# A change to a kernel

A Trainium2 kernel in Tile. Each change is traced through the code before it is run; then its result is given, and at the end why.

## The inputs

From the reference program:

~~~python
D_MODEL = 1024
BATCH = 1
SEQ = 512
DEPTH = 2
N_A = DEPTH // 2
N_B = DEPTH - N_A
HG_HEADS = 8
HG_EXPAND = 128
HG_FDIM = HG_HEADS * HG_EXPAND
HG_HEAD_V = D_MODEL // HG_HEADS
HG_CHUNK = 64
DA_HEADS = 8
DA_HEAD_DIM = D_MODEL // (2 * DA_HEADS)
DA_V_DIM = 2 * DA_HEAD_DIM
DA_QDIM = DA_HEADS * 2 * DA_HEAD_DIM
DA_VDIM_TOTAL = DA_HEADS * DA_V_DIM
Q_BLOCK = 128
REL_BUCKETS = 32
REL_MAX_DIST = 128
D_FF = 2816
CONV_W = 3
EPS = 1e-6
kernel_name = 'yoco_hgrn2_diffattn_convffn'
_drawn_inputs = setup_inputs
def setup_inputs(seed: int = 0) -> dict:
    key = jax.random.key(seed)
    ks = jax.random.split(key, 22)
    def nrm(k, shape, scale):
        return jax.random.normal(k, shape, jnp.float32) * scale
    def gain(k, shape):
        return 1.0 + nrm(k, shape, 0.02)
    D = D_MODEL
    return {
        'x': nrm(ks[0], (BATCH, SEQ, D), 1.0),
        'a_w_in': nrm(ks[1], (N_A, D, 3 * HG_FDIM + HG_HEADS * HG_HEAD_V), D ** -0.5),
        'a_w_out': nrm(ks[2], (N_A, HG_HEADS * HG_HEAD_V, D), (HG_HEADS * HG_HEAD_V) ** -0.5),
        'a_gnorm': gain(ks[3], (N_A, HG_HEADS * HG_HEAD_V)),
        'a_lb_logits': nrm(ks[4], (N_A + 1, HG_FDIM), 0.5),
        'b_w_q': nrm(ks[5], (N_B, D, DA_QDIM), D ** -0.5),
        'b_w_o': nrm(ks[6], (N_B, DA_VDIM_TOTAL, D), DA_VDIM_TOTAL ** -0.5),
        'b_lam_q1': nrm(ks[7], (N_B, DA_HEAD_DIM), 0.1),
        'b_lam_k1': nrm(ks[8], (N_B, DA_HEAD_DIM), 0.1),
        'b_lam_q2': nrm(ks[9], (N_B, DA_HEAD_DIM), 0.1),
        'b_lam_k2': nrm(ks[10], (N_B, DA_HEAD_DIM), 0.1),
        'b_subln': gain(ks[11], (N_B, DA_V_DIM)),
        'kv_norm': gain(ks[12], (D,)),
        'kv_w': nrm(ks[13], (D, DA_QDIM + DA_VDIM_TOTAL), D ** -0.5),
        'rel_table': nrm(ks[14], (REL_BUCKETS, DA_HEADS), 0.5),
        'norm_mix': gain(ks[15], (DEPTH, D)),
        'norm_ffn': gain(ks[16], (DEPTH, D)),
        'ffn_w_up': nrm(ks[17], (DEPTH, D, 2 * D_FF), D ** -0.5),
        'ffn_conv_w': nrm(ks[18], (DEPTH, CONV_W, 2 * D_FF), CONV_W ** -0.5),
        'ffn_conv_b': nrm(ks[19], (DEPTH, 2 * D_FF), 0.02),
        'ffn_w_down': nrm(ks[20], (DEPTH, D_FF, D), D_FF ** -0.5),
        'final_norm': gain(ks[21], (D,)),
    }
def setup_inputs(seed=0):
    import zlib
    import numpy as np
    out = dict(_drawn_inputs(seed))
    spreads = {}
    factors = {'a_gnorm': 4.178,
     'b_lam_k1': 24.272,
     'b_lam_q2': 21.912,
     'b_lam_k2': 33.955,
     'b_subln': 24.53,
     'kv_norm': 4.083,
     'norm_ffn': 2.907,
     'final_norm': 7.537,
     'b_lam_q1': 8.0,
     'ffn_conv_b': 2.777}
    for name, (base, spread) in spreads.items():
        noise = np.random.default_rng([zlib.crc32(name.encode()), seed]).standard_normal(out[name].shape)
        drawn = base * np.exp(spread * noise) if base else spread * noise
        out[name] = __import__('jax').numpy.asarray(drawn.astype(out[name].dtype))
    for name, factor in factors.items():
        out[name] = (out[name] * factor).astype(out[name].dtype)
    return out
~~~

## The kernel

This version passes the check below. Parts that the changes do not touch are left out, as marked.

~~~python
import math
from contextlib import ExitStack
import numpy as np
import concourse.bass as bass
import concourse.tile as tile
from concourse import mybir
from concourse._compat import with_exitstack
F32 = mybir.dt.float32
F32R = mybir.dt.float32r
I32 = mybir.dt.int32
AF = mybir.ActivationFunctionType
ALU = mybir.AluOpType
AX = mybir.AxisListType
PSUM = bass.MemoryType.PSUM
P = 128
T = 512
D = 1024
KD = D // P
NH = 8
DFF = 2816
KF = DFF // P
EPS = 1e-6
KB, QB = 6, 3
class Trunk:
    def __init__(self, tc, a, o):
        self.tc, self.nc, self.a, self.o = tc, tc.nc, a, o
    def enter(self, ctx):
        tc = self.tc
        self.cp = ctx.enter_context(tc.tile_pool(name="const", bufs=1))
        self.wp = ctx.enter_context(tc.tile_pool(name="weights", bufs=3))
        self.xp = ctx.enter_context(tc.tile_pool(name="xsplit", bufs=2 * KD))
        self.sp = ctx.enter_context(tc.tile_pool(name="small", bufs=2))
        self.dp = ctx.enter_context(tc.tile_pool(name="scratch", bufs=1, space=bass.MemoryType.DRAM))
    def const(self, shape, name, src=None, dt=F32):
        t = self.cp.tile(shape, dt, tag=name, name=name)
        if src is not None:
            self.nc.sync.dma_start(t, src)
        return t
    def split(self, x, hi, lo, gain=None):
        nc = self.nc
        if gain is None:
            i = nc.scalar.copy(hi, x)
            j = nc.vector.tensor_tensor(lo, x, hi.bitcast(F32), ALU.subtract)
        else:
            i = nc.scalar.activation(hi, x, AF.Identity, scale=gain)
            j = nc.vector.scalar_tensor_tensor(lo, x, gain, hi.bitcast(F32), ALU.mult, ALU.subtract)
        self.last = (i.ins, j.ins)
    def x_split(self, n, g, pool=None):
        pool = pool or self.xp
        g = None if g is None else self.gain(g, n)
        hi = pool.tile([P, T], F32R, tag="xs", name=f"xh{n}", bufs=2 * KD)
        lo = pool.tile([P, T], F32R, tag="xs", name=f"xl{n}", bufs=2 * KD)
        self.split(self.x[n], hi, lo, g)
        return hi, lo
    def weights(self, src, width=1024, gain=None, k0=0, cols=P):
        st = self.wp.tile([P, 1024], F32, tag="wst", name="wst", bufs=3)
        self.nc.sync.dma_start(st[:, :width], src)
        return self.weight_parts(st, width, gain, k0, cols)
    def weight_tiles(self):
        return (self.wp.tile([P, 1024], F32R, tag="whi", name="whi"),
                self.wp.tile([P, 1024], F32R, tag="wlo", name="wlo"))
    def weight_parts(self, st, width=1024, gain=None, k0=0, cols=P):
        hi, lo = self.weight_tiles()
        if gain is None:
            self.split(st[:, :width], hi[:, :width], lo[:, :width])
        else:
            for k in range(width // cols):
                c = slice(k * cols, (k + 1) * cols)
                self.split(st[:, c], hi[:, c], lo[:, c], self.gain(gain, k0 + k))
        return hi, lo
    def mm3(self, out, s, m, start, stop):
        mm = self.nc.tensor.matmul
        mm(out, s[0], m[0], start=start, stop=False)
        mm(out, s[0], m[1], start=False, stop=False)
        mm(out, s[1], m[0], start=False, stop=stop)
    def banks(self, ctx, name, **tags):
        self.ps = ctx.enter_context(self.tc.tile_pool(name=f"ps_{name}", bufs=1, space=PSUM, reuse_waits="tile"))
        self.tags = tags
    def bank(self, tag="mm"):
        n, size = self.tags[tag]
        return self.ps.tile([P, size * T], F32, tag=tag, name=tag, bufs=n)
    def proj(self, ps, w, xs, ks, first=0, last=KD - 1):
        hi, lo = w[0], w[1]
        for k in ks:
            j = k - w[2] if len(w) > 2 else k
            c = slice(j * P, (j + 1) * P)
            self.mm3(ps, (hi[:, c], lo[:, c]), xs[k], k == first, k == last)
    def proj_first(self, items, xs, last, between=()):
        for n, (ps, w) in enumerate(items):
            self.proj(ps, w, xs, range(last))
            if n < len(between):
                between[n]()
        for ps, w in items:
            self.proj(ps, w, xs, [last])
    def norm_steps(self, acc, name, tag):
        got = []
        return (lambda: got.append(self.sums(acc, tag)),
                lambda: got.append(self.rstd(got[0], name, tag))), got
    def sq_add(self, acc, x, first):
        nc = self.nc
        if first:
            nc.scalar.activation(acc, x, AF.Square)
        else:
            sq = self.sp.tile([P, T], F32, tag="sq", name="sq", bufs=2)
            nc.scalar.activation(sq, x, AF.Square)
            nc.vector.tensor_tensor(acc, acc, sq, ALU.add)
    def rsqrt(self, out, ms, n):
        v, sp = self.nc.vector, self.sp
        def tmp(dt=F32):
            return sp.tile([P, 4], dt, tag="rs", name="rs", bufs=6)[:, :n]
        i = tmp(I32)
        v.tensor_scalar(i, ms.bitcast(I32), -0.5, float(0x5F3759DF), ALU.mult, ALU.add)
        r = i.bitcast(F32)
        for step in range(3):
            t, u, rn = tmp(), tmp(), out if step == 2 else tmp()
            v.scalar_tensor_tensor(t, r, -0.5, ms, ALU.mult, ALU.mult)
            v.tensor_tensor(u, t, r, ALU.mult)
            v.scalar_tensor_tensor(rn, u, 1.5, r, ALU.add, ALU.mult)
            r = rn
    def sums(self, acc, tag, chunks=range(4)):
        ss = self.bank(tag)
        for c in chunks:
            self.nc.tensor.matmul(ss[:, c:c + 1], acc[:, c * P:(c + 1) * P], self.ones[:, 0:1], start=True, stop=True)
        return ss
    def rstd(self, ss, name, tag, n=D):
        nc, sp = self.nc, self.sp
        ms = sp.tile([P, 4], F32, tag="rms", name=f"rms_{name}")
        nc.vector.tensor_scalar(ms, ss[:, 0:4], 1.0 / n, EPS, ALU.mult, ALU.add)
        rc = sp.tile([P, 4], F32, tag="rcol", name=f"rcol_{name}")
        self.rsqrt(rc, ms, 4)
        dg = sp.tile([P, 4, P], F32, tag="rdiag", name=f"rdiag_{name}", bufs=1)
# ... lines 132 to 135 left out
        rb = sp.tile([P, T], F32, tag="rbc", name=f"rbc_{name}")
        nc.scalar.copy(rb, rb_ps)
        return rb, rc
    def setup(self):
        nc, a = self.nc, self.a
        nc.scalar.preload_act_table_set("sigmoid_and_others")
        self.gains = self.cp.tile([P, 7, KD], F32, tag="gains", name="gains")
        nc.scalar.dma_start(self.gains, a["gains"])
        self.x = [self.const([P, T], f"x{n}") for n in range(KD)]
        self.ones = self.const([P, P], "ones")
        nc.gpsimd.memset(self.ones, 1.0)
    def setup_rest(self):
        nc, a = self.nc, self.a
        pk = self.cp.tile([P, 497], F32, tag="pack", name="pack")
        nc.scalar.dma_start(pk, a["pack"])
        self.ident = pk[:, 0:128]
        self.lbl = pk[:, 128:144].rearrange("p (r h) -> p r h", r=2)
        self.cw = pk[:, 144:408].rearrange("p (l i n) -> p l i n", l=2, i=3)
        self.cb = pk[:, 408:496].rearrange("p (l n) -> p l n", l=2)
        self.subg = pk[:, 496:497]
        self.mask = self.cp.tile([P, 144], I32, tag="mask", name="mask")
        nc.scalar.dma_start(self.mask, a["c_mask"])
    def gain(self, which, n):
        return self.gains[:, which, n:n + 1]
    def hgrn(self, start, xs, acc, on_tile):
        tc, nc, a, sp = self.tc, self.nc, self.a, self.sp
        v, s = nc.vector, nc.scalar
        with ExitStack() as ctx:
            hp = ctx.enter_context(tc.tile_pool(name="hgrn", bufs=1))
# ... lines 165 to 175 left out
            dl = hp.tile([P, NH], F32, tag="dl", name="dl")
            v.tensor_tensor(dl, self.lbl[:, 0], self.lbl[:, 1], ALU.subtract)
            lb = hp.tile([P, NH], F32, tag="lb", name="lb")
            om = hp.tile([P, NH], F32, tag="om", name="om")
            s.activation(lb, dl, AF.Sigmoid)
            s.activation(om, dl, AF.Sigmoid, scale=-1.0)
            scd = [hp.tile([P, 4, P], F32, tag=f"scd{i}", name=f"scd{i}") for i in range(2)]
            sd = [hp.tile([P, 4, 32], F32, tag=f"sd{i}", name=f"sd{i}") for i in range(2)]
            for t in scd + sd:
                nc.gpsimd.memset(t, 0.0)
            oacc = hp.tile([P, T], F32, tag="oacc", name="oacc")
            ys = [(hp.tile([P, T], F32R, tag=f"yh{h}", name=f"yh{h}"),
                   hp.tile([P, T], F32R, tag=f"yl{h}", name=f"yl{h}")) for h in range(NH)]
            def big(tag, name, bufs):
                return hp.tile([P, T], F32, tag=tag, name=name, bufs=bufs)
            def project(n):
                w = self.weights(a["w_fqg"][n])
                ps = self.bank("mm")
                self.proj(ps, w, xs, range(KD))
                return ps
            def values(qt):
                ws = [self.weights(a["w_i"][qt, hf]) for hf in range(2)]
                vt = hp.tile([P, 4, 256], F32, tag="vt", name="vt", bufs=2)
                for j in range(4):
                    ps = self.bank("mm")
                    tk = slice(j * P, (j + 1) * P)
                    for k in range(KD):
                        hi, lo = ws[k // 4]
                        c = slice((k % 4) * 256, (k % 4) * 256 + 256)
                        self.mm3(ps[:, :256], (xs[k][0][:, tk], xs[k][1][:, tk]), (hi[:, c], lo[:, c]),
                                 k == 0, k == KD - 1)
                    s.activation(vt[:, j], ps[:, :256], AF.Identity, scale=rc[:, j:j + 1])
                return vt
            def prep(h, f_ps, q_ps):
# ... lines 210 to 215 left out
                F = big("F", "F", 1)
# ... lines 217 to 223 left out
                r1 = hp.tile([P, 10, P], F32, tag="r1", name="r1", bufs=2)
# ... lines 225 to 232 left out
                suf = hp.tile([P, 2, P], F32, tag="suf", name="suf")
                tot = hp.tile([P, P], F32, tag="tot", name="tot")
# ... lines 235 to 243 left out
                r2 = hp.tile([P, 7, 32, 4], F32, tag="r2", name="r2", bufs=1)
# ... lines 245 to 252 left out
                su2 = hp.tile([P, 2, 32], F32, tag="su2", name="su2")
                tot16 = hp.tile([P, 32], F32, tag="tot16", name="tot16")
# ... lines 255 to 269 left out
                while b < 128:
# ... lines 271 to 279 left out
                    tn = hp.tile([P, n], F32, tag=f"tot{2 * b}", name=f"tot{2 * b}")
# ... lines 281 to 284 left out
            def intra(h, vt, r1, r2, qs, ks, tt):
# ... lines 286 to 300 left out
                for u in range(8):
                    c, g = u // 2, u % 2
                    mm(pb[64 * g:64 * g + 32, 64 + c * 32:96 + c * 32], ks[32][:, 64 * u:64 * u + 32],
                       qs[32][:, 64 * u + 32:64 * u + 64], start=True, stop=True, tile_position=(0, 64 * g))
                for c in range(4):
                    mm(pb[0:64, 192 + c * 64:256 + c * 64], ks[64][:, P * c:P * c + 64],
                       qs[64][:, P * c + 64:P * c + 128], start=True, stop=True, tile_position=(0, 0))
                ch = lambda t, c: t[:, c * P:(c + 1) * P]
                vh = lambda j: vt[:, j, (h % 2) * P:(h % 2 + 1) * P]
                q128, k128 = qs[128], ks[128]
                pk = self.bank("at")
                for c in range(3):
                    nc.tensor.transpose(ch(pk, c), ch(k128, c), self.ident)
                kt = hp.tile([P, 3 * P], F32, tag="kt", name="kt")
                s.copy(kt, pk[:, 0:3 * P])
                pv = self.bank("at")
                for c in range(3):
                    mm(ch(pv, c), ch(kt, c), vh(c), start=True, stop=True)
                S = hp.tile([P, 3, P], F32, tag="S", name="S")
                s.copy(S[:, 0], ch(pv, 0))
                for c in (1, 2):
                    v.scalar_tensor_tensor(S[:, c], S[:, c - 1], tt[:, c:c + 1], ch(pv, c), ALU.mult, ALU.add)
                sdt, sct = sd[h % 2], scd[h % 2]
                pav = pa.rearrange("p (c x) -> p c x", c=4)
# ... lines 325 to 331 left out
                def put(dst, m, src):
                    m = m.unsqueeze(1).broadcast_to([P, 4] + list(m.shape)[1:])
                    v.copy_predicated(dst, m, src)
                put(sdv[:, :, 0:4], m1[:, 0:4], p1[:, :, 0:4])
# ... lines 336 to 338 left out
                for n in range(2):
                    put(sd16[:, :, 1:4, n], m2[:, 0:3, n], p2[:, :, 0:3, n])
                    put(sd16[:, :, 2:4, n], m2[:, 3:5, n], p2[:, :, 3:5, n])
                    put(sd16[:, :, 3, n], m2[:, 5, n], p2[:, :, 5, n])
                m16 = mk[:, 128:144].unsqueeze(1).broadcast_to([P, 4, 16])
                v.copy_predicated(sdt[:, :, 16:32], m16, pb[:, 0:64].rearrange("p (c o) -> p c o", c=4))
                for g in range(4):
                    row = slice(32 * g, 32 * g + 32)
                    s.copy(sct[row, :, 32 * g:32 * g + 32], sdt[row])
                for g in range(2):
                    row = slice(64 * g, 64 * g + 32)
                    s.copy(sct[row, :, 64 * g + 32:64 * g + 64],
                           pb[row, 64:192].rearrange("p (c o) -> p c o", c=4))
                s.copy(sct[0:64, :, 64:128], pb[0:64, 192:448].rearrange("p (c o) -> p c o", c=4))
                po = self.bank("at")
                for j in range(4):
                    mm(ch(po, j), vh(j), sct[:, j], start=True, stop=(j == 0))
                    if j:
                        mm(ch(po, j), S[:, j - 1], ch(q128, j), start=False, stop=True)
                return po
            def gate(h, g_ps):
                ge, sg = big("tmp", "ge", 4), big("tmp", "sg", 4)
                v.tensor_tensor(ge, g_ps, rb, ALU.mult)
                s.activation(sg, ge, AF.Sigmoid)
                gg = big("gg", "gg", 2)
                v.tensor_tensor(gg, ge, sg, ALU.mult)
                return gg
            def keep(h, po):
                o = big("o", "o", 2)
                self.sq_add(oacc, po, h == 0)
                s.copy(o, po)
                return o
            def readout(h, o, gg):
                y = big("tmp", "y", 4)
                v.scalar_tensor_tensor(y, o, self.gain(6, h), gg, ALU.mult, ALU.mult)
                self.split(y, *ys[h])
            vt, pr, o = {}, {}, {}
            for h in range(NH):
                if h:
                    f_ps, q_ps = project(3 * h), project(3 * h + 1)
                pr[h] = prep(h, f_ps, q_ps)
                if h % 2 == 0:
                    vt[h // 2] = values(h // 2)
                if h:
                    o[h - 1] = keep(h - 1, intra(h - 1, vt[(h - 1) // 2], *pr.pop(h - 1)))
                if h > 1:
                    readout(h - 2, o[h - 2], gate(h - 2, project(3 * h - 4)))
                if h == 2:
                    self.bias_vector()
            gg = [gate(h, project(3 * h + 2)) for h in (NH - 2, NH - 1)]
            readout(NH - 2, o[NH - 2], gg[0])
            o[NH - 1] = keep(NH - 1, intra(NH - 1, vt[3], *pr.pop(NH - 1)))
            readout(NH - 1, o[NH - 1], gg[1])
            steps, got = self.norm_steps(oacc, "o", "at")
            self.residual(a["w_ao"], ys, KD, on_tile, lambda: got[1][0], True, between=steps,
                          extra=[self.bank("at") for _ in range(2)])
    def residual(self, w_src, ys, kt, on_tile, rb=None, late=False, extra=(), between=(), final=None):
        v = self.nc.vector
        def finish(n, ps):
            if rb is not None:
                t = self.sp.tile([P, T], F32, tag="res", name="res", bufs=1)
                v.tensor_tensor(t, ps, rb(), ALU.mult)
                v.tensor_tensor(self.x[n], self.x[n], t, ALU.add)
            else:
                v.tensor_tensor(self.x[n], self.x[n], ps, ALU.add)
            on_tile(n)
        n0 = 0
        if late:
            n0 = 3
            banks = (list(extra) + [self.bank() for _ in range(n0)])[:n0]
            items = [(banks[n], self.weights(w_src[n])) for n in range(n0)]
            self.proj_first(items, ys, kt - 1, between)
            for n in range(n0):
                finish(n, items[n][0])
        for n in range(n0, KD):
            if final is not None and n == KD - 1:
                self.last_tile(w_src[n], ys, kt, *final)
                break
            ps = self.bank()
            for k0 in range(0, kt, 8):
                wd = min(8, kt - k0)
                w = self.weights(w_src[n, :, k0 * P:(k0 + wd) * P], wd * P) + (k0,)
                self.proj(ps, w, ys, range(k0, k0 + wd), 0, kt - 1)
            finish(n, ps)
    def last_tile(self, w_src, ys, kt, acc, out):
        nc, v, sp = self.nc, self.nc.vector, self.sp
        ws = []
        for k0 in range(0, kt, 8):
            wd = min(8, kt - k0)
            ws.append(self.weights(w_src[:, k0 * P:(k0 + wd) * P], wd * P))
        x = self.x[KD - 1]
        def product(ps, half, ks):
            t = slice(half * 256, half * 256 + 256)
            for k in ks:
                hi, lo = ws[k // 8]
                c = slice(k % 8 * P, k % 8 * P + P)
                self.mm3(ps[:, :256], (hi[:, c], lo[:, c]), (ys[k][0][:, t], ys[k][1][:, t]), k == 0, k == kt - 1)
        def squares(ps, half):
            t = slice(half * 256, half * 256 + 256)
            v.tensor_tensor(x[:, t], x[:, t], ps[:, :256], ALU.add)
            sq = sp.tile([P, T], F32, tag="sq", name="sq", bufs=2)
            nc.scalar.activation(sq[:, t], x[:, t], AF.Square)
            v.tensor_tensor(acc[:, t], acc[:, t], sq[:, t], ALU.add)
        def factor(half):
            ss = self.sums(acc, "mm", (2 * half, 2 * half + 1))
            ms = sp.tile([P, 4], F32, tag="rms", name="rms_fin")
            v.tensor_scalar(ms[:, :2], ss[:, 2 * half:2 * half + 2], 1.0 / D, EPS, ALU.mult, ALU.add)
            rc = sp.tile([P, 4], F32, tag="rcol", name="rcol_fin")
            self.rsqrt(rc[:, :2], ms[:, :2], 2)
            dg = sp.tile([P, 4, P], F32, tag="rdiag", name="rdiag_fin", bufs=1)
            for c in range(2):
                v.tensor_scalar(dg[:, c], self.ident, rc[:, c:c + 1], None, ALU.mult)
            return dg
        def finish(half, dg):
            t = slice(half * 256, half * 256 + 256)
            rb_ps = self.bank()
            nc.tensor.matmul(rb_ps[:, :256], self.ones, dg[:, 0:2].rearrange("p c t -> p (c t)"), start=True, stop=True)
            rb = sp.tile([P, T], F32, tag="rbc", name="rbc_fin")
            nc.scalar.copy(rb[:, :256], rb_ps[:, :256])
            for n0 in range(0, KD, 2):
                y = self.xp.tile([P, 2, 256], F32, tag="xs", name="fin", bufs=2 * KD)
                for n in (n0, n0 + 1):
                    if n in (3, 6):
                        g = self.xp.tile([P, T], F32, tag="xs", name="fing", bufs=2 * KD)
                        nc.scalar.activation(g[:, :256], self.x[n][:, t], AF.Identity, scale=self.gain(5, n))
                        nc.gpsimd.tensor_tensor(y[:, n - n0], g[:, :256], rb[:, :256], ALU.mult)
                    else:
                        v.scalar_tensor_tensor(y[:, n - n0], self.x[n][:, t], self.gain(5, n), rb_ps[:, :256],
                                               ALU.mult, ALU.mult)
                (nc.sync if n0 % 4 else nc.scalar).dma_start(
                    out[n0:n0 + 2, :, t].rearrange("n p t -> p n t"), y)
        first, second = self.bank(), self.bank()
        product(first, 0, range(kt))
        squares(first, 0)
        product(second, 1, range(8))
        dg = factor(0)
        product(second, 1, range(8, kt))
        finish(0, dg)
        squares(second, 1)
        finish(1, factor(1))
    def ffn(self, layer, xs, acc, on_tile, final=None):
        tc, nc, a = self.tc, self.nc, self.a
        v, s = nc.vector, nc.scalar
        with ExitStack() as ctx:
            fp = ctx.enter_context(tc.tile_pool(name=f"ffn{layer}", bufs=1, reuse_waits="tile"))
            self.banks(ctx, f"ffn{layer}", mm=(8, 1))
            us = [fp.tile([P, T + 2], F32, tag=f"u{i}", name=f"u{i}") for i in range(3)]
            for u in us:
                nc.gpsimd.memset(u[:, 0:2], 0.0)
            hid = [(fp.tile([P, T], F32R, tag=f"hh{j}", name=f"hh{j}"),
                    fp.tile([P, T], F32R, tag=f"hl{j}", name=f"hl{j}")) for j in range(KF)]
            count = 0
            def conv(ps, n):
                nonlocal count
                u = us[count % 3]
                count += 1
                w = lambda i: self.cw[:, layer, i, n:n + 1]
                v.tensor_tensor(u[:, 2:], ps, rb, ALU.mult)
                c = fp.tile([P, T], F32, tag="c", name="c", bufs=3)
                s.activation(c, u[:, 2:], AF.Identity, bias=self.cb[:, layer, n:n + 1], scale=w(2))
                v.scalar_tensor_tensor(c, u[:, 1:T + 1], w(1), c, ALU.mult, ALU.add)
                v.scalar_tensor_tensor(c, u[:, 0:T], w(0), c, ALU.mult, ALU.add)
                return c
            def pair(j, pg, pv):
                cg = conv(pg, j)
                s.activation(cg, cg, AF.Silu)
                cv = conv(pv, KF + j)
                v.tensor_tensor(cv, cv, cg, ALU.mult)
                self.split(cv, *hid[j])
            up = a["w_up"][layer]
            first = [(self.bank("mm"), self.weights(up[n])) for n in range(3)]
            steps, got = self.norm_steps(acc, f"f{layer}", "mm")
            self.proj_first(first, xs, KD - 1, steps)
            rb = got[1][0]
            ps3 = self.bank("mm")
            self.proj(ps3, self.weights(up[3]), xs, range(KD))
            pair(0, first[0][0], first[1][0])
            pair(1, first[2][0], ps3)
            for j in range(2, KF):
                pp = []
                for n in (2 * j, 2 * j + 1):
                    ps = self.bank("mm")
                    self.proj(ps, self.weights(up[n]), xs, range(KD))
                    pp.append(ps)
                pair(j, *pp)
            self.residual(a["w_down"][layer], hid, KF, on_tile, final=final)
    def bias_vector(self):
        nc, a = self.nc, self.a
        tab = self.sp.tile([P, T], F32, tag="sq", name="btab", bufs=2)
        nc.scalar.dma_start(tab[0:32, 0:NH + 384], a["rel"])
        u = self.sp.tile([P, T], F32, tag="sq", name="bvec", bufs=2)
        nc.scalar.dma_start(u[0:NH, 0:384], a["c_neg"])
        ps = self.bank("at")
        nc.tensor.matmul(ps[:NH, :384], tab[0:32, 0:NH], tab[0:32, NH:NH + 384], start=True, stop=True)
        nc.vector.tensor_tensor(u[0:NH, 0:384], u[0:NH, 0:384], ps[:NH, :384], ALU.add)
        self.bdram = self.dp.tile([NH, 384], F32, tag="bdram", name="bdram")
        nc.sync.dma_start(self.bdram, u[0:NH, 0:384])
    def attention(self, xkv, acc, on_tile):
        tc, nc, a = self.tc, self.nc, self.a
        v, s = nc.vector, nc.scalar
        mm = nc.tensor.matmul
        with ExitStack() as ctx:
            ap = ctx.enter_context(tc.tile_pool(name="attn", bufs=2, reuse_waits="tile"))
            self.banks(ctx, "attn", mm=(2, 1), sc=(2, 2), ot=(2, 1))
            anti = ap.tile([P, P], F32, tag="anti", name="anti", bufs=1)
            nc.sync.dma_start(anti, a["c_anti"])
            nb = ap.tile([P, NH, 256], F32, tag="nb", name="nb", bufs=1)
            def bias(h0):
                hk = ap.tile([P, 2, 256], F32, tag="pm", name="hk")
                for i in range(2):
                    row = self.bdram[h0 + i, 0:256]
                    nc.sync.dma_start(hk[:, i], bass.AP(row.tensor, row.offset, [[1, P], [1, 256]]))
                pb = self.bank("ot")
                mm(pb, anti, hk.rearrange("p i x -> p (i x)"), start=True, stop=True)
                s.copy(nb[:, h0:h0 + 2].rearrange("p i x -> p (i x)"), pb)
            def minus_lambda():
                lm = ap.tile([64, 4], F32, tag="lm", name="lm", bufs=1)
                nc.sync.dma_start(lm, a["lam"])
                pr = ap.tile([64, 2], F32, tag="lmp", name="lmp", bufs=1)
                v.tensor_tensor(pr, lm[:, 0:4:2], lm[:, 1:4:2], ALU.mult)
                pl = self.bank("ot")
                mm(pl[:, 0:2], self.ones[0:64, :], pr, start=True, stop=True)
                e = ap.tile([P, 2], F32, tag="lme", name="lme", bufs=1)
                s.activation(e, pl[:, 0:2], AF.Exp)
                d = ap.tile([P, 1], F32, tag="lmd", name="lmd", bufs=1)
                v.tensor_tensor(d, e[:, 1:2], e[:, 0:1], ALU.subtract)
                lam = ap.tile([P, 1], F32, tag="lam", name="lam", bufs=1)
                v.tensor_scalar(lam, d, -LAMBDA_INIT, None, ALU.add)
                return lam
            kq_w = [self.weights(a["w_kq"][n], gain=2 + n) for n in range(2)]
            items = [(self.bank(), w) for w in kq_w]
            steps, got = self.norm_steps(acc, "n1", "ot")
            self.proj_first(items, xkv, KD - 1, steps)
            rb, rc = got[1]
            rbq = ap.tile([P, T], F32, tag="rbq", name="rbq", bufs=1)
            v.tensor_scalar(rbq, rb, -0.125, None, ALU.mult)
            ys = [(ap.tile([P, T], F32R, tag=f"yh{h}", name=f"yh{h}", bufs=1),
                   ap.tile([P, T], F32R, tag=f"yl{h}", name=f"yl{h}", bufs=1)) for h in range(NH)]
            def evac(ps, by):
                t = ap.tile([P, T], F32, tag="kq", name="kq")
                v.tensor_tensor(t, ps, by, ALU.mult)
                return t
            lower, upper = slice(0, 64), slice(64, 128)
            def queries(ps):
                q = evac(ps, rbq)
                t = ap.tile([P, 2, T], F32R, tag="qs", name="qs")
                for c, (own, other) in enumerate(((lower, upper), (upper, lower))):
                    s.copy(t[own, c], q[own])
                    v.tensor_tensor(t[other, c], q[own], t[own, c].bitcast(F32), ALU.subtract)
                return t
            def keys(ps):
                k = evac(ps, rb)
                hi = ap.tile([P, 2, T], F32R, tag="kh", name="kh")
                lo = ap.tile([P, T], F32R, tag="kl", name="kl")
                for c, (own, other) in enumerate(((lower, upper), (upper, lower))):
                    s.copy(hi[own, c], k[own])
                    nc.gpsimd.tensor_copy(hi[other, c], k[own])
                    v.tensor_tensor(lo[own], k[own], hi[own, c].bitcast(F32), ALU.subtract)
                return hi, lo
            def values(qt):
                ws = [self.weights(a["w_v"][qt, hf], gain=2, k0=4 * hf, cols=256) for hf in range(2)]
                vt = ap.tile([P, 4, 256], F32, tag="vt", name="vt")
                for j in range(4):
                    ps = self.bank()
                    tk = slice(j * P, (j + 1) * P)
                    for k in range(KD):
                        hi, lo = ws[k // 4]
                        c = slice((k % 4) * 256, (k % 4) * 256 + 256)
                        self.mm3(ps[:, :256], (xkv[k][0][:, tk], xkv[k][1][:, tk]), (hi[:, c], lo[:, c]),
                                 k == 0, k == KD - 1)
                    s.activation(vt[:, j], ps[:, :256], AF.Identity, scale=rc[:, j:j + 1])
                return vt
            def head(h, kt, qt, vt):
                sums = ap.tile([P, 2, 4], F32, tag="sums", name="sums")
                r0 = ap.tile([P, 4], F32, tag="r0", name="r0")
                po = self.bank("ot")
                ms = ap.tile([P, 4], F32, tag="oms", name="oms")
                for i in range(4):
                    n = (i + 1) * P
                    far = max(0, n - 256)
                    sc = self.bank("sc").rearrange("p (c x) -> p c x", c=2)
                    for c in range(2):
                        row = slice(64 * c, 64 * c + 64)
                        qi = slice(i * P, (i + 1) * P)
                        mm(sc[:, c, :n], qt[:, c, qi], kt[0][:, c, 0:n], start=True, stop=False)
                        mm(sc[:, c, :n], qt[row, c, qi], kt[1][row, 0:n], start=False, stop=True)
                    st = ap.tile([P, 2, 2], F32, tag="stat", name="stat", bufs=4)
                    if far:
                        v.tensor_reduce(st[:, :, 0], sc[:, :, 0:far], AX.X, ALU.min)
                    pt = ap.tile([P, 2, T], F32, tag="p", name="p", bufs=2)
                    for c in range(2):
                        v.tensor_tensor_reduce(sc[:, c, far:n], sc[:, c, far:n], nb[:, h, 256 - n + far:], 1.0,
                                               st[:, c, 0:1] if far else 3e38, ALU.add, ALU.min, st[:, c, 1:2])
                        s.activation(pt[:, c, :n], sc[:, c, :n], AF.Exp, bias=st[:, c, 1:2], scale=-1.0,
                                     accum_out=sums[:, c, i:i + 1])
                    r1 = ap.tile([P, 2], F32, tag="r1", name="r1", bufs=4)
                    v.reciprocal(r1[:, 0:1], sums[:, 1, i:i + 1])
                    v.scalar_tensor_tensor(r1[:, 1:2], sums[:, 0, i:i + 1], r1[:, 0:1], lam, ALU.mult, ALU.mult)
                    at = ap.tile([P, T], F32, tag="pm", name="at")
                    v.scalar_tensor_tensor(at[:, :n], pt[:, 1, :n], r1[:, 1:2], pt[:, 0, :n], ALU.mult, ALU.add)
                    tp = self.bank("ot")
                    for j in range(i + 1):
                        nc.tensor.transpose(tp[:, j * P:(j + 1) * P], at[:, j * P:(j + 1) * P], self.ident)
                    aT = ap.tile([P, T], F32, tag="aT", name="aT")
                    s.copy(aT[:, :n], tp[:, :n])
                    oi = slice(i * P, (i + 1) * P)
                    for j in range(i + 1):
                        mm(po[:, oi], aT[:, j * P:(j + 1) * P],
                           vt[:, j, (h % 2) * P:(h % 2 + 1) * P], start=(j == 0), stop=(j == i))
                    v.reciprocal(r0[:, i:i + 1], sums[:, 0, i:i + 1])
                    sq = self.sp.tile([P, T], F32, tag="sq", name="sq", bufs=2)
                    s.activation(sq[:, :P], po[:, oi], AF.Square, scale=r0[:, i:i + 1], accum_out=ms[:, i:i + 1])
                me = ap.tile([P, 4], F32, tag="ome", name="ome")
                v.tensor_scalar(me, ms, 1.0 / P, EPS, ALU.mult, ALU.add)
                r = ap.tile([P, 4], F32, tag="or", name="or")
                self.rsqrt(r, me, 4)
                v.tensor_tensor(r, r, r0, ALU.mult)
                on = ap.tile([P, T], F32, tag="on", name="on")
                for i in range(4):
                    oi = slice(i * P, (i + 1) * P)
                    s.activation(on[:, oi], po[:, oi], AF.Identity, scale=r[:, i:i + 1])
                tp = self.bank("ot")
                for i in range(4):
                    oi = slice(i * P, (i + 1) * P)
                    nc.tensor.transpose(tp[:, oi], on[:, oi], self.ident)
                self.split(tp, *ys[h], self.subg2)
            for h in range(NH):
                if h:
                    kp = self.bank()
                    self.proj(kp, self.weights(a["w_kq"][2 * h], gain=2), xkv, range(KD))
                    qp = self.bank()
                    self.proj(qp, self.weights(a["w_kq"][2 * h + 1], gain=3), xkv, range(KD))
                else:
                    kp, qp = items[0][0], items[1][0]
                kt, qt = keys(kp), queries(qp)
                if h % 2 == 0:
                    vt = values(h // 2)
                if h == 0:
                    lam = minus_lambda()
                    for h0 in range(0, NH, 2):
                        bias(h0)
                head(h, kt, qt, vt)
            b2 = self.bank("sc")
            self.residual(a["w_o"], ys, KD, on_tile, None, True, extra=[b2[:, 0:T], b2[:, T:2 * T]])
LAMBDA_INIT = 0.8 - 0.6 * math.exp(-0.3 * 1)
def build(tc, a, o, stop=None):
    nc = tc.nc
    with ExitStack() as ctx:
        t = Trunk(tc, a, o)
        t.enter(ctx)
        t.setup()
        def stage(g):
            acc = t.sp.tile([P, T], F32, tag="acc", name="acc")
            xs = []
            def on_tile(n):
                if g is not None:
                    xs.append(t.x_split(n, None if g == "plain" else g))
                t.sq_add(acc, t.x[n], n == 0)
            return xs, acc, on_tile
        xs, acc, _ = stage(0)
        st = [t.wp.tile([P, 1024], F32, tag="wst", name="wst", bufs=3) for _ in range(2)]
        for what, n in (("x", 0), (0, 0), ("x", 1), (1, 0), ("x", 2), ("x", 3), (0, 1), (1, 1),
                        ("x", 4), ("x", 5), ("x", 6), ("x", 7)):
            if what == "x":
                nc.sync.dma_start(t.x[n], a["x_t"][n])
            else:
                c = slice(n * T, (n + 1) * T)
                nc.sync.dma_start(st[what][:, c], a["w_fqg"][what][:, c])
        raw = [t.weight_tiles() for _ in range(2)]
        for n in range(KD):
            xs.append(t.x_split(n, 0))
            if n in (0, 3):
                c = slice(0, T) if n == 0 else slice(T, 2 * T)
                for w, (hi, lo) in zip(st, raw):
                    t.split(w[:, c], hi[:, c], lo[:, c])
        def dump():
            for n in range(KD):
                nc.sync.dma_start(o["out_t"][n], t.x[n])
        nxt = stage(1)
        t.hgrn(raw, xs, acc, nxt[2])
        t.subg2 = t.const([P, 1], "subg2")
        nc.vector.tensor_scalar(t.subg2, t.subg, 1.0 - LAMBDA_INIT, None, ALU.mult)
        if stop == "x1":
            return dump()
        xs, acc, nxt = nxt[0], nxt[1], stage("plain")
        t.ffn(0, xs, acc, nxt[2])
        if stop == "x2":
            return dump()
        xs, acc, nxt = nxt[0], nxt[1], stage(4)
        t.attention(xs, acc, nxt[2])
        if stop == "x3":
            return dump()
        xs, acc, nxt = nxt[0], nxt[1], stage(None)
        t.ffn(1, xs, acc, nxt[2], (nxt[1], o["out_t"]))
def columns(vec):
    return np.ascontiguousarray(vec.reshape(-1, P).T)
def by_tile(w):
    k, n = w.shape
    return np.ascontiguousarray(w.reshape(k // P, P, n // P, P).transpose(2, 1, 0, 3).reshape(n // P, P, k))
def by_quarter(w):
    return np.ascontiguousarray(w.reshape(2, 4, P, 4, 256).transpose(3, 0, 2, 1, 4).reshape(4, 2, P, 1024))
def score_mask():
    s = np.arange(P) % 32
    m = np.zeros((P, 144), np.int32)
    kinds = [("q", 0), ("q", 1), ("q", 2), ("q", 3), (1, 0), (2, 0), (2, 1), (3, 0), (3, 2), (3, 1)]
    for y, (i, g) in enumerate(kinds):
        for n in range(8):
            if i == "q":
                m[:, y * 8 + n] = s == 4 * n + g
            else:
                m[:, y * 8 + n] = s == 4 * n + i - 1 - g
    kinds = [(1, 0), (2, 0), (3, 0), (2, 1), (3, 1), (3, 2)]
    for y, (i, g) in enumerate(kinds):
        for n in range(2):
            m[:, 80 + y * 8 + n * 4:80 + y * 8 + n * 4 + 4] = (s // 4 == 4 * n + i - 1 - g)[:, None]
    m[:, 128:144] = (s < 16)[:, None]
    return m
def t5_buckets():
    edges = [0] + list(range(1, 16))
    rel = 128 - (np.arange(384) - 127)
    bucket = np.where(rel < 16, rel, 0)
# ... lines 760 to 763 left out
    for y in range(384):
        if rel[y] >= 0:
            hot[bucket[y], y] += 1
            hot[31, y] -= 1
    neg = np.broadcast_to(np.where(rel >= 0, 0, -1e30).astype(np.float32), (NH, 384))
    return hot, np.ascontiguousarray(neg)
def pack(i):
    hot, neg = t5_buckets()
    i = {k: np.asarray(v) for k, v in i.items()}
    w_in = i["a_w_in"][0]
    q, f, iv, g = (w_in[:, n * D:(n + 1) * D] for n in range(4))
    fqg = np.stack([by_tile(f), by_tile(q), by_tile(g)], 1).reshape(24, P, D)
    d = {
# ... lines 777 to 793 left out
        "w_v": by_quarter(i["kv_w"][:, D:]),
        "w_o": by_tile(i["b_w_o"][0]),
        "c_neg": neg,
        "c_anti": np.ascontiguousarray(-np.eye(P, dtype=np.float32)[::-1]),
# ... lines 798 to 800 left out
def kernel(**inputs):
# ... lines 802 to 805 left out
    a = {k[3:-5]: nc.dram_tensor(k, v.shape, mybir.dt.from_np(v.dtype), kind="ExternalInput").ap()
         for k, v in arrays.items()}
    out = nc.dram_tensor("out_0_dram", (KD, P, T), F32, kind="ExternalOutput").ap()
# ... lines 809 to 811 left out
    got = np.asarray(r.results[0]["out_0_dram"]).reshape(D, T)
    return np.ascontiguousarray(got.T).reshape(1, T, D)
~~~

## The check

Each version is built for the chip and then run in the instruction-level simulator with its race detector on. The run must end, and the outputs must be finite and agree with the reference within bounds. A version can fail by a data race, a semaphore race, a deadlock, NaN or inf, wrong values, a read of memory that it has not written, or a refusal by the build. The simulator fills memory that was never written with NaN and refuses most reads of bytes that still belong to an earlier tile. Tile gives a tile its slot at its first write; tiles of one tag take their slots in the order in which the code first writes them, while other ready work may be reordered; a deadlock over slots is found when the kernel is built. The race detector takes semaphore waits and drains, with what follows from them, as order. Queue order serves between TensorE's matmuls and transposes, except in the row-tile case below; on another engine it does not order a compute instruction's write after an earlier compute instruction's read, whatever the distance. It also counts as data races, when nothing orders them, two engines on one PSUM bank and 32-partition quadrant, reads included; two matmuls from different row tiles of one tiling mode into one bank and quadrant; and two Pool instructions in which different Q7 cores both read or both write the same 16 partitions, the cores being counted from each operand's start partition. A wait on an engine's compute instruction covers its earlier compute instructions. Most reads of SBUF or PSUM bytes last written under another tensor's name are refused, padding included.

## Change 1, to the kernel above

~~~diff
--- before.py
+++ after.py
@@ -420,6 +420,28 @@
                 w = self.weights(w_src[n, :, k0 * P:(k0 + wd) * P], wd * P) + (k0,)
                 self.proj(ps, w, ys, range(k0, k0 + wd), 0, kt - 1)
             finish(n, ps)
+    def residual_halves(self, w_src, ys, on_tile, extra):
+        v, half = self.nc.vector, KD // 2
+        def add(n, ps):
+            v.tensor_tensor(self.x[n], self.x[n], ps, ALU.add)
+        def load(n, k0):
+            return self.weights(w_src[n, :, k0 * P:(k0 + half) * P], half * P) + (k0,)
+        for n in range(KD):
+            ps = self.bank()
+            self.proj(ps, load(n, 0), ys, range(half), 0, half - 1)
+            add(n, ps)
+        items = [(ps, load(n, half)) for n, ps in enumerate(list(extra) + [self.bank()])]
+        for ps, w in items:
+            self.proj(ps, w, ys, range(half, KD - 1), half)
+        for n, (ps, w) in enumerate(items):
+            self.proj(ps, w, ys, [KD - 1], half)
+            add(n, ps)
+            on_tile(n)
+        for n in range(len(items), KD):
+            ps = self.bank()
+            self.proj(ps, load(n, half), ys, range(half, KD), half)
+            add(n, ps)
+            on_tile(n)
     def last_tile(self, w_src, ys, kt, acc, out):
         nc, v, sp = self.nc, self.nc.vector, self.sp
         ws = []
@@ -539,24 +561,26 @@
         mm = nc.tensor.matmul
         with ExitStack() as ctx:
             ap = ctx.enter_context(tc.tile_pool(name="attn", bufs=2, reuse_waits="tile"))
-            self.banks(ctx, "attn", mm=(2, 1), sc=(2, 2), ot=(2, 1))
+            self.banks(ctx, "attn", mm=(2, 1), sc=(4, 1), po=(2, 1))
             anti = ap.tile([P, P], F32, tag="anti", name="anti", bufs=1)
             nc.sync.dma_start(anti, a["c_anti"])
-            nb = ap.tile([P, NH, 256], F32, tag="nb", name="nb", bufs=1)
             def bias(h0):
+                nb = ap.tile([P, 2, T], F32, tag="nb", name="nb")
+                nc.gpsimd.memset(nb[:, :, 0:256], 0.0)
                 hk = ap.tile([P, 2, 256], F32, tag="pm", name="hk")
                 for i in range(2):
                     row = self.bdram[h0 + i, 0:256]
                     nc.sync.dma_start(hk[:, i], bass.AP(row.tensor, row.offset, [[1, P], [1, 256]]))
-                pb = self.bank("ot")
+                pb = self.bank("sc")
                 mm(pb, anti, hk.rearrange("p i x -> p (i x)"), start=True, stop=True)
-                s.copy(nb[:, h0:h0 + 2].rearrange("p i x -> p (i x)"), pb)
+                s.copy(nb[:, :, 256:T], pb.rearrange("p (i x) -> p i x", i=2))
+                return nb
             def minus_lambda():
                 lm = ap.tile([64, 4], F32, tag="lm", name="lm", bufs=1)
                 nc.sync.dma_start(lm, a["lam"])
                 pr = ap.tile([64, 2], F32, tag="lmp", name="lmp", bufs=1)
                 v.tensor_tensor(pr, lm[:, 0:4:2], lm[:, 1:4:2], ALU.mult)
-                pl = self.bank("ot")
+                pl = self.bank("sc")
                 mm(pl[:, 0:2], self.ones[0:64, :], pr, start=True, stop=True)
                 e = ap.tile([P, 2], F32, tag="lme", name="lme", bufs=1)
                 s.activation(e, pl[:, 0:2], AF.Exp)
@@ -567,7 +591,7 @@
                 return lam
             kq_w = [self.weights(a["w_kq"][n], gain=2 + n) for n in range(2)]
             items = [(self.bank(), w) for w in kq_w]
-            steps, got = self.norm_steps(acc, "n1", "ot")
+            steps, got = self.norm_steps(acc, "n1", "sc")
             self.proj_first(items, xkv, KD - 1, steps)
             rb, rc = got[1]
             rbq = ap.tile([P, T], F32, tag="rbq", name="rbq", bufs=1)
@@ -608,59 +632,59 @@
                                  k == 0, k == KD - 1)
                     s.activation(vt[:, j], ps[:, :256], AF.Identity, scale=rc[:, j:j + 1])
                 return vt
-            def head(h, kt, qt, vt):
+            def head(h, kt, qt, vt, nb):
                 sums = ap.tile([P, 2, 4], F32, tag="sums", name="sums")
                 r0 = ap.tile([P, 4], F32, tag="r0", name="r0")
-                po = self.bank("ot")
                 ms = ap.tile([P, 4], F32, tag="oms", name="oms")
+                po = self.bank("po")
                 for i in range(4):
                     n = (i + 1) * P
-                    far = max(0, n - 256)
-                    sc = self.bank("sc").rearrange("p (c x) -> p c x", c=2)
+                    oi = slice(i * P, n)
+                    if i < 2:
+                        sc = self.bank("sc").rearrange("p (c x) -> p c x", c=2)
+                        sc = [sc[:, c, :n] for c in range(2)]
+                    else:
+                        sc = [self.bank("sc")[:, :n] for c in range(2)]
+                    st = ap.tile([P, 2], F32, tag="stat", name="stat", bufs=4)
+                    pt = ap.tile([P, 2, T], F32, tag="p", name="p")
                     for c in range(2):
                         row = slice(64 * c, 64 * c + 64)
-                        qi = slice(i * P, (i + 1) * P)
-                        mm(sc[:, c, :n], qt[:, c, qi], kt[0][:, c, 0:n], start=True, stop=False)
-                        mm(sc[:, c, :n], qt[row, c, qi], kt[1][row, 0:n], start=False, stop=True)
-                    st = ap.tile([P, 2, 2], F32, tag="stat", name="stat", bufs=4)
-                    if far:
-                        v.tensor_reduce(st[:, :, 0], sc[:, :, 0:far], AX.X, ALU.min)
-                    pt = ap.tile([P, 2, T], F32, tag="p", name="p", bufs=2)
+                        mm(sc[c], qt[:, c, oi], kt[0][:, c, 0:n], start=True, stop=False)
+                        mm(sc[c], qt[row, c, oi], kt[1][row, 0:n], start=False, stop=True)
                     for c in range(2):
-                        v.tensor_tensor_reduce(sc[:, c, far:n], sc[:, c, far:n], nb[:, h, 256 - n + far:], 1.0,
-                                               st[:, c, 0:1] if far else 3e38, ALU.add, ALU.min, st[:, c, 1:2])
-                        s.activation(pt[:, c, :n], sc[:, c, :n], AF.Exp, bias=st[:, c, 1:2], scale=-1.0,
+                        v.tensor_tensor_reduce(sc[c], sc[c], nb[:, h % 2, T - n:], 1.0, 3e38, ALU.add, ALU.min,
+                                               st[:, c:c + 1])
+                        s.activation(pt[:, c, :n], sc[c], AF.Exp, bias=st[:, c:c + 1], scale=-1.0,
                                      accum_out=sums[:, c, i:i + 1])
                     r1 = ap.tile([P, 2], F32, tag="r1", name="r1", bufs=4)
                     v.reciprocal(r1[:, 0:1], sums[:, 1, i:i + 1])
                     v.scalar_tensor_tensor(r1[:, 1:2], sums[:, 0, i:i + 1], r1[:, 0:1], lam, ALU.mult, ALU.mult)
                     at = ap.tile([P, T], F32, tag="pm", name="at")
                     v.scalar_tensor_tensor(at[:, :n], pt[:, 1, :n], r1[:, 1:2], pt[:, 0, :n], ALU.mult, ALU.add)
-                    tp = self.bank("ot")
+                    tp = self.bank("sc")
                     for j in range(i + 1):
                         nc.tensor.transpose(tp[:, j * P:(j + 1) * P], at[:, j * P:(j + 1) * P], self.ident)
                     aT = ap.tile([P, T], F32, tag="aT", name="aT")
                     s.copy(aT[:, :n], tp[:, :n])
-                    oi = slice(i * P, (i + 1) * P)
                     for j in range(i + 1):
                         mm(po[:, oi], aT[:, j * P:(j + 1) * P],
                            vt[:, j, (h % 2) * P:(h % 2 + 1) * P], start=(j == 0), stop=(j == i))
                     v.reciprocal(r0[:, i:i + 1], sums[:, 0, i:i + 1])
                     sq = self.sp.tile([P, T], F32, tag="sq", name="sq", bufs=2)
                     s.activation(sq[:, :P], po[:, oi], AF.Square, scale=r0[:, i:i + 1], accum_out=ms[:, i:i + 1])
+                o = ap.tile([P, T], F32, tag="o", name="o")
+                s.copy(o, po)
                 me = ap.tile([P, 4], F32, tag="ome", name="ome")
                 v.tensor_scalar(me, ms, 1.0 / P, EPS, ALU.mult, ALU.add)
                 r = ap.tile([P, 4], F32, tag="or", name="or")
                 self.rsqrt(r, me, 4)
                 v.tensor_tensor(r, r, r0, ALU.mult)
-                on = ap.tile([P, T], F32, tag="on", name="on")
+                by_token = o.rearrange("p (i x) -> p i x", i=4)
+                v.tensor_tensor(by_token, by_token, r.unsqueeze(2).broadcast_to([P, 4, P]), ALU.mult)
+                tp = self.bank("sc")
                 for i in range(4):
                     oi = slice(i * P, (i + 1) * P)
-                    s.activation(on[:, oi], po[:, oi], AF.Identity, scale=r[:, i:i + 1])
-                tp = self.bank("ot")
-                for i in range(4):
-                    oi = slice(i * P, (i + 1) * P)
-                    nc.tensor.transpose(tp[:, oi], on[:, oi], self.ident)
+                    nc.tensor.transpose(tp[:, oi], o[:, oi], self.ident)
                 self.split(tp, *ys[h], self.subg2)
             for h in range(NH):
                 if h:
@@ -673,13 +697,11 @@
                 kt, qt = keys(kp), queries(qp)
                 if h % 2 == 0:
                     vt = values(h // 2)
+                    nb = bias(h)
                 if h == 0:
                     lam = minus_lambda()
-                    for h0 in range(0, NH, 2):
-                        bias(h0)
-                head(h, kt, qt, vt)
-            b2 = self.bank("sc")
-            self.residual(a["w_o"], ys, KD, on_tile, None, True, extra=[b2[:, 0:T], b2[:, T:2 * T]])
+                head(h, kt, qt, vt, nb)
+            self.residual_halves(a["w_o"], ys, on_tile, [self.bank("po") for _ in range(2)])
 LAMBDA_INIT = 0.8 - 0.6 * math.exp(-0.3 * 1)
 def build(tc, a, o, stop=None):
     nc = tc.nc
~~~

### Trace

**1. The diff, hunk by hunk.**
- New `residual_halves`: two passes over `w_o`, tags `mm`, `po`, `wst`, `whi`, `wlo`, `xs`; two adds into each `self.x[n]`.
- Banks: `mm=(2,1)`, `sc=(4,1)`, `po=(2,1)`; `ot` is gone.
- `nb` becomes [P,2,512] per head pair, with a GpSimd memset on columns 0:256; `pb` moves to `sc`.
- `pl` and `norm_steps` move to `sc`.
- `head`: one-bank score tiles, one `tensor_tensor_reduce` over all n columns, `st` [P,2], `tp` on `sc`, and tag `o` replaces `on`.
- Loop: `bias(h)` on even h; `residual_halves` with two `po` banks.

**2. PSUM space.** 2+4+2 = 8 banks, the whole of a partition. `rstd` is partly left out; the `rb_ps` lines are not printed and are not guessed at.

**3. SBUF space, per partition.** `nb`: 8×256×4 = 8192 B before, 2 bufs × 2×512×4 = 8192 B after. `o` is 2×2048 B, like `on`. `stat` does not grow. No growth.

**4. Slots of `sc`, four in all.** Allocation order before the heads, the left-out `rb_ps` lines of `rstd` apart: `ss`, then `pb`, then `pl`. Each is read by an instruction whose inputs already exist.
- i=0: one score tile, then `tp`. i=1: the same.
- i=2 and i=3: two score tiles, then `tp`.
- End of head: one `tp`, read by `self.split`.

Does a tile wait on a slot whose release needs that tile? `tp` needs `at`, `at` needs both `pt` halves, and the Exp that writes `pt` is the last read of a score tile. At most three tiles are needed at once, so no cycle forms. `po` has its own tag, freed by `s.copy(o, po)`.

**5. Two groups in one bank, i<2.** The view is [P,2,256]. At i=1, c=0 fills columns 0:256 and c=1 fills 256:512 of one bank. The order is: c0 `start=True`, c0 `stop=True`, c1 `start=True`, c1 `stop=True`. The Trainium skill, "PSUM — Partial Sum Buffer", states that a first matmul clears the written-bits of the whole bank and leaves the data. Group c0 is closed before c1 starts, and c1's start sets bits on its own columns before its second matmul adds. Both sums are right if the four run in this order.

**6. Row tiles in that bank.** `mm(sc[c], qt[row, c, oi], kt[1][row, 0:n], start=False, stop=True)` uses `row = slice(64 * c, 64 * c + 64)`. For c=0 the operands start at partition 0 with 64 rows; for c=1 they start at partition 64. The Trainium skill, "TensorE: Matmul & The Clock Gate", ties the tile's row position to the start partition of the operands. These are therefore two row tiles of one 64-row mode. Both outputs have 128 partitions, so both cover all four quadrants.

Which banks do they write?
- Before: `sc=(2, 2)` gave a tile of 1024 columns, with c=0 at columns 0:512 and c=1 at 512:1024. The banks differed on every trip.
- After, i=0: columns 0:128 and 256:384, one bank.
- After, i=1: columns 0:256 and 256:512, one bank.
- After, i=2 and i=3: `self.bank("sc")` is called once per c, giving two live tiles and two banks.

**7. What orders the two 64-row matmuls at i=0 and i=1?** All four matmuls stand in the first `for c` loop. The `tensor_tensor_reduce` calls come in a second loop, after all four. No other engine's access to this bank lies between the c0 64-row matmul and the c1 64-row matmul.

Only the 128-row `start=True` matmul of c1 stands between them. It is another TensorE instruction, with queue order and no semaphore on the c0 matmul. Tile gives two TensorE instructions queue order only, and the check excludes queue order across row tiles.

Could a wait of the c1 matmuls cover it? They wait on `qt[:, 1]`, `kt[0][:, 1]` and `kt[1][upper]`, written in `queries` and `keys` by ScalarE, GpSimd and VectorE from `kp` and `qp`. None of those writes follows from the c0 score matmul. The first write of the slot waits on the earlier tile's readers, which precede both matmuls.

The PSUM page also states that different row tiles may not write one bank at once and that software must synchronise them. The pair at h=0, i=0 is a counted race on one bank and quadrant. It recurs at i=0 and i=1 of all eight heads.

**8. Bias columns.** The old slice was `nb[:, h, 256 - n + far:]` on score columns far:n. The new slice is `nb[:, h % 2, T - n:]`, with the old 256 values at 256:512.
- n=128: 384:512, old 128:256.
- n=256: 256:512, old 0:256.
- n=384: 128 zeros, then the 256 values; far was 128.
- n=512: 256 zeros, then the values.

Adding zero on the far columns and taking the minimum from 3e38 reproduces the old statistic. The memset and the copy together write all 512 columns of each new `nb` before it is read. The memset target is SBUF, legal for GpSimd. The reduce has one PSUM tensor input.

**9. Tags `nb` and `pm`.** `nb` has two slots. `bias(4)` reuses the slot of `bias(0)`, last read in head 1. `hk` shares `pm` with `at`, both 2048 B, and is freed by the `anti` matmul. The writes are in code order, so nothing blocks.

**10. Output scaling.** `po` holds tokens on partitions, with block i at columns i×128. `r[:, i]` broadcast over [P,4,128] matches the old per-block `scale=r[:, i:i + 1]`. `s.copy(o, po)` follows all four blocks. Only ScalarE reads `po`, and Tile serialises it against TensorE on that bank.

**11. `residual_halves` sums.** With half=4, `load(n, 0)` takes columns 0:512; `proj` runs k=0..3 with first=0, last=3. `load(n, 4)` takes 512:1024 with j=k−4. For `items`, k=4..6 runs with start at k=4 and no stop, since last=7. Then `[KD - 1]` gives start False and stop True. Each item has its own bank. For n=3..7, k=4..7 runs whole. Every `x[n]` receives all eight k once, and `on_tile(n)` follows the second add.

**12. Slots there.** The three items hold three `whi` and three `wlo` slots; the pool has `bufs=3`, so they fit. The first pass frees its slots as its matmuls end. `on_tile` needs 16 `xs` slots held by `xkv`, whose last readers are the head 7 projections. The two `po` extras wait only on heads 6 and 7. No deadlock arises.

**13. Weighing.** Space, slots, bias indices, scaling and the split residual all close on printed lines. One fault stands: the two 64-row matmuls from partitions 0 and 64 write one bank for i<2, ordered by queue order alone. The fault holds on every schedule and is met at head 0, block 0. The remaining doubt is whether the 128-row matmul between them counts as order; the check's rule names semaphore waits and drains, and none is printed there. The forecast is a data race, of the PSUM bank conflict kind.

Verdict before the run: it fails with a data race (chance of passing: 14 in 100).

### Result

The version failed with a data race.

~~~text
PsumBankConflict: PSUM bank conflict (core 0): PE WRITE(sc_6184) and the earlier PE WRITE(sc_6184) both use PSUM bank 2, partitions 0-31, and nothing orders them: the earlier instruction is PE instruction #3489 and engine PE is only synchronized with PE instructions through #3438. PSUM collision: two Tensor Engine matmuls from different row tiles (stationary operands at SBUF partitions 0 and 64, tiling mode 64x128) write the same PSUM bank quadrant (partitions 0-127 and 0-127) without ordering. The PE array runs different row tiles of one tiling mode concurrently; on trn2 this is NRT error 1004 (PSUM_COLLISION) at 4 or more fp32 columns per matmul and silently wrong sums at 1-2 columns.
Prior Instruction I-6188 :  PE Matmult out=[dt.float32@sc_6184_set:[[512, 128], [1, 128]]] in=[dt.float32r@kl_6017_set:[[512, 64], [1, 128]], dt.float32r@qs_6026_set:[[1024, 64], [1, 128]]] start_tensor_calc=False stop_tensor_calc=True tile_size=(64, 128) tile_position=(0, 0) 
Current Instruction I-6190 :  PE Matmult out=[dt.float32@sc_6184_set+256:[[512, 128], [1, 128]]] in=[dt.float32r@kl_6017_set+32768:[[512, 64], [1, 128]], dt.float32r@qs_6026_set+66048:[[1024, 64], [1, 128]]] start_tensor_calc=False stop_tensor_calc=True tile_size=(64, 128) tile_position=(64, 0)  update:S[PE_49]+=4
~~~

## Trying a fix

Step 7 found this: I-6188 (#3489, position (0, 0)) and I-6190 (position (64, 0)) both write bank 2 of `sc_6184`, and the known synchronization reaches only #3438. The `+256` and 128 columns are block 0. The `if i < 2` arm must supply one bank per component.

~~~diff
--- before.py
+++ after.py
@@ -641,9 +641,5 @@
                     n = (i + 1) * P
                     oi = slice(i * P, n)
-                    if i < 2:
-                        sc = self.bank("sc").rearrange("p (c x) -> p c x", c=2)
-                        sc = [sc[:, c, :n] for c in range(2)]
-                    else:
-                        sc = [self.bank("sc")[:, :n] for c in range(2)]
+                    sc = [self.bank("sc")[:, :n] for c in range(2)]
                     st = ap.tile([P, 2], F32, tag="stat", name="stat", bufs=4)
                     pt = ap.tile([P, 2, T], F32, tag="p", name="p")
~~~

Every block now takes the path already used for i=2 and i=3, so the two 64-row matmuls write different live banks, and a slot is reused only after its readers. PSUM stays at 2+4+2 = 8 banks. Two scores and one `tp` need three of four `sc` slots, in code order, so no deadlock is expected. The earlier stop may have hidden a fault in later heads or `residual_halves`; traced orders and sums there close. Chance of passing: 88 in 100.

The patched version passed the check.

The run confirms that one bank per score component clears the reported conflict and that all eight heads and `residual_halves` then finish with values in bounds; the patched version was not run on a chip. The patch cures the fault. It gives up the shared score tile at i=0 and i=1, so each of those trips takes one more `sc` bank. No other printed place needs the same mending.

## Why change 1 failed

The deciding rule stands in the message and in the Trainium skill, "PSUM — Partial Sum Buffer": different row tiles of one tiling mode must not write one bank and quadrant without synchronisation. The same two 64-row matmuls stand in the original kernel, where `sc=(2, 2)` gave each c its own bank.

A chip would be harmed if the two overlap: that page reports error 1004 at four or more fp32 columns, and these write 128. The failing version on a chip: not run.

The trace in hindsight. Steps 6 and 7 decided it, and both hold. The doubt of step 13 is settled: the 128-row matmul between the pair does not count as order. The message shows i=0; it does not name the head, and head 0 is likely. A conflict at i=1: not run.

Steps 2 and 4 rested partly on the left-out `rb_ps` lines of `rstd`. The patched version keeps the code of steps 8 to 12 unchanged, which agrees with their closing in the simulator. The trace named no second fault.

To carry over. When a change shrinks or merges PSUM tiles, list the matmuls that now share a bank and compare the start partitions and row counts of their operands. Matmuls from two row tiles of one tiling mode that write the same quadrant need separate banks, or an order between them that comes from semaphore waits or a drain, even at disjoint columns.
